# A change to a kernel

A Trainium2 kernel in Tile. Each change is traced through the code before it is run; then its result is given, and at the end why.

## The inputs

From the reference program:

~~~python
D_MODEL = 1024
BATCH = 1
SEQ = 512
DEPTH = 2
N_MIXERS = 2
EPS = 1e-6
BLOCK = 128
RET_HEADS = D_MODEL // 256
RET_DK = 256
RET_DV = 2 * RET_DK
RET_QK = RET_HEADS * RET_DK
RET_V = RET_HEADS * RET_DV
RET_IN = 2 * RET_QK + 2 * RET_V
ROPE_BASE = 10000.0
SB_HEADS = D_MODEL // 64
SB_DH = 64
SB_IN = 3 * SB_HEADS * SB_DH
D_FF = 2816
CONV_W = 3
kernel_name = "hybrid_retention_stickbreaking_convffn"
_drawn_inputs = setup_inputs
def setup_inputs(seed: int = 0) -> dict:
    key = jax.random.key(seed)
    ks = jax.random.split(key, 16)
    n_ret = (DEPTH + 1) // 2
    n_sb = DEPTH // 2
    nrm = lambda k, shape, fan_in: jax.random.normal(k, shape, jnp.float32) * fan_in ** -0.5
    gain = lambda k, shape: 1.0 + 0.02 * jax.random.normal(k, shape, jnp.float32)
    return {
        "x": jax.random.normal(ks[0], (BATCH, SEQ, D_MODEL), jnp.float32),
        "ret_norm": gain(ks[1], (n_ret, D_MODEL)),
        "ret_w_in": nrm(ks[2], (n_ret, D_MODEL, RET_IN), D_MODEL),
        "ret_w_out": nrm(ks[3], (n_ret, RET_V, D_MODEL), RET_V),
        "sb_norm": gain(ks[4], (n_sb, D_MODEL)),
        "sb_w_in": nrm(ks[5], (n_sb, D_MODEL, SB_IN), D_MODEL),
        "sb_w_out": nrm(ks[6], (n_sb, SB_HEADS * SB_DH, D_MODEL), SB_HEADS * SB_DH),
        "ffn_norm": gain(ks[7], (DEPTH, D_MODEL)),
        "ffn_w_up": nrm(ks[8], (DEPTH, D_MODEL, 2 * D_FF), D_MODEL),
        "ffn_conv_w": nrm(ks[9], (DEPTH, CONV_W, 2 * D_FF), CONV_W),
        "ffn_conv_b": 0.02 * jax.random.normal(ks[10], (DEPTH, 2 * D_FF), jnp.float32),
        "ffn_w_down": nrm(ks[11], (DEPTH, D_FF, D_MODEL), D_FF),
        "final_norm": gain(ks[12], (D_MODEL,)),
    }
def setup_inputs(seed=0):
    import zlib
    import numpy as np
    out = dict(_drawn_inputs(seed))
    spreads = {}
    factors = {'sb_norm': 5.093, 'ffn_norm': 3.006, 'ffn_conv_b': 3.062, 'final_norm': 2.89}
    for name, (base, spread) in spreads.items():
        noise = np.random.default_rng([zlib.crc32(name.encode()), seed]).standard_normal(out[name].shape)
        drawn = base * np.exp(spread * noise) if base else spread * noise
        out[name] = __import__('jax').numpy.asarray(drawn.astype(out[name].dtype))
    for name, factor in factors.items():
        out[name] = (out[name] * factor).astype(out[name].dtype)
    return out
~~~

## The kernel

This version passes the check below. Parts that the changes do not touch are left out, as marked.

~~~python
from contextlib import ExitStack
import numpy as np
import concourse.bass as bass
import concourse.tile as tile
from concourse import mybir
from concourse._compat import with_exitstack
F32 = mybir.dt.float32
F32R = mybir.dt.float32r
AF = mybir.ActivationFunctionType
ALU = mybir.AluOpType
AX = mybir.AxisListType
P = 128
D = 1024
S = 512
KD = D // P
NT = S // P
EPS = 1e-6
RH, DK, DV = 4, 256, 512
SBH, DH = 16, 64
NPAIR = SBH // 2
DFF = 2816
NF = DFF // P
CH = 1024
STAGES = (((0, 8), (8, 16), (16, 22)), ((0, 8), (8, 14), (14, 18)))
FAST = (2, 2)
# ... lines 26 to 31 stand in the diff
    def __init__(self, ctx, tc, t):
        self.tc, self.nc, self.t = tc, tc.nc, t
        self.const = ctx.enter_context(tc.tile_pool(name="const", bufs=1))
        self.wp = ctx.enter_context(tc.tile_pool(name="wp", bufs=1))
        self.ap = ctx.enter_context(tc.tile_pool(name="ap", bufs=1))
# ... lines 37 to 45 stand in the diff
    def phase(self, which):
        if self.pp is not None:
# ... lines 48 to 66 stand in the diff
        return self.pt.tile([P, cols], F32, tag="att", bufs=4, name=self.name("att"))
    def psum(self, tag, bufs):
        return self.pt.tile([P, S], F32, tag=tag, bufs=bufs, name=self.name(tag))
    def one(self, cols=S):
        return self.pt.tile([P, cols], F32, tag="one", bufs=1, name=self.name("one"))
    def split(self, src, tag, cols=S, scale=None):
        nc = self.nc
        hi, lo = self.sb(tag[0], cols, F32R), self.sb(tag[1], cols, F32R)
        if scale is None:
            nc.scalar.copy(hi, src)
            nc.vector.tensor_sub(lo, src, hi.bitcast(F32))
        else:
# ... lines 79 to 96 stand in the diff
    def mm3(self, out, a, b, start, stop):
        mm = self.nc.tensor.matmul
        mm(out, a[0], b[0], start=start, stop=False)
        mm(out, a[0], b[1], start=False, stop=False)
        mm(out, a[1], b[0], start=False, stop=stop)
    def wchunk(self, name, i, cols=CH):
        return self.chunk(self.t[name][i][:, :cols], cols)
    def first4(self, name, load=False):
        ps = [self.att() for _ in range(4)]
        for k in range(KD):
# ... lines 107 to 113 stand in the diff
            for m in range(4):
                c = slice(m * P, (m + 1) * P)
                self.mm3(ps[m], (w[0][:, c], w[1][:, c]), self.xs[k], k == 0, k == KD - 1)
        return ps
    def proj(self, w, xs, out=None):
        ps = self.acc() if out is None else out
        n = len(xs)
        for k in range(n):
            c = slice(k * P, (k + 1) * P)
            self.mm3(ps, (w[0][:, c], w[1][:, c]), xs[k], k == 0, k == n - 1)
        return ps
    def out_proj(self, name, base, ys, last):
        for _ in self.out_proj_steps(name, base, ys, last):
            pass
    def out_proj_steps(self, name, base, ys, last):
        n = len(ys)
        for c in range(4):
            w = self.wchunk(name, base + c, n * 256)
            for mm in range(2):
                ps = self.acc()
                for k in range(n):
                    s = slice(k * 256 + mm * P, k * 256 + mm * P + P)
                    self.mm3(ps, (w[0][:, s], w[1][:, s]), ys[k], k == 0, k == n - 1)
                    yield
                self.add_to_x(2 * c + mm, ps, last)
    def add_to_x(self, m, ps, last):
        self.nc.vector.tensor_add(self.x[m], self.x[m], ps)
# ... lines 141 to 151 stand in the diff
            self.sq = self.sb("rr")
            nc.scalar.activation(self.sq, self.x[0], AF.Square)
        else:
            q = self.sb("tt")
            nc.scalar.activation(q, self.x[m], AF.Square)
            nc.vector.tensor_add(self.sq, self.sq, q)
    def rsqrt(self, sq, n, tag):
        nc = self.nc
        hl = self.split(sq, ("tt", "tt"))
        ps = self.one()
        for i in range(2):
            nc.tensor.matmul(ps, self.ones, hl[i], start=i == 0, stop=i == 1)
        rt = self.sb("tt")
        nc.scalar.activation(rt, ps, AF.Sqrt, scale=1.0 / n, bias=self.eps)
        r = self.sb(tag)
        nc.vector.reciprocal(r, rt)
        return r
    def token_major_r(self):
        nc = self.nc
        d = self.sb("tt")
        d3 = d.rearrange("p (a b) -> p a b", a=NT)
        for i in range(NT):
            nc.vector.tensor_mul(d3[:, i], self.r[:, i * P : (i + 1) * P], self.ident)
        rc = self.const.tile([P, NT], F32, tag="rc", bufs=2, name=self.name("rc"))
        nc.vector.tensor_reduce(rc, d3, axis=AX.X, op=ALU.add)
        return rc
    def setup(self):
        nc, t = self.nc, self.t
        c = lambda n, cols, dt=F32: self.const.tile([P, cols], dt, name=n)
        self.vec = c("vec", t["vec"].shape[1])
        nc.scalar.dma_start(self.vec[:, : 5 * KD], t["vec"][:, : 5 * KD])
        self.x = [c(f"x{m}", S) for m in range(KD)]
# ... lines 184 to 187 left out
        nc.scalar.activation(c("table", 1), self.eps, AF.Sqrt)
        self.gate = c("gate", 1)
        self.diag = c("diag", S)
        nc.vector.memset(self.diag, 0.0)
        warm = self.one()
        for i in range(WARM):
            nc.tensor.matmul(warm[:, :HALF], self.ones.bitcast(F32), self.diag[:, :HALF], start=i == 0, stop=i == WARM - 1)
        self.ident = self.diag[:, S - P :]
        nc.gpsimd.affine_select(
# ... lines 197 to 246 stand in the diff
            lo = min(j * P, S - 256)
            n = S - lo
            ps = self.att()
            if j == NT - 1:
                for i in range(2):
                    nc.tensor.matmul(ps[:, :P], tail[2 + i], tail[i], start=i == 0, stop=i == 1)
                pj = self.sb("pp")
                nc.vector.tensor_mul(pj[:, :P], ps[:, :P], dec[:, P : 2 * P])
                out.append((S - P, P, [pj[:, :P]]))
                break
            for i in range(2):
                a = [x[:, j * P : (j + 1) * P] for x in k[i]]
                self.mm3(ps[:, :n], a, [x[:, lo:] for x in q[i]], i == 0, i == 1)
            pj = self.sb("tt")
            nc.vector.tensor_mul(pj[:, :n], ps[:, :n], dec[:, P - j * P + lo : P - j * P + lo + n])
            hi, lw = self.sb("pp", S, F32R), self.sb("pp", S, F32R)
            nc.scalar.copy(hi[:, :n], pj[:, :n])
# ... lines 264 to 270 stand in the diff
            o = self.att()
            for j, (lo, n, pj) in enumerate(p):
                a = [x[:, m * P : (m + 1) * P] for x in v[j]]
                if j < NT - 1:
# ... lines 275 to 281 stand in the diff
                q = self.sb("tt")
# ... lines 283 to 327 stand in the diff
            ps = self.proj(self.wchunk(f"up{l}", f - 2 - 2 * (f // NF)), self.xs)
        u, c = self.sb("tt"), self.sb("tt")
        b = 5 * KD + (l * 2 * NF + f) * 4
        w = [self.vec[:, b + i : b + i + 1] for i in range(4)]
        nc.vector.tensor_mul(u, ps, self.r)
        nc.scalar.activation(c, u, AF.Identity, scale=w[2], bias=w[3])
# ... lines 334 to 340 stand in the diff
        nc.scalar.activation(g, g, AF.Silu)
        if f % 2 == 0:
            self.pair = self.sb("ar", 8 * Q)
        y = self.pair[:, 6 * Q :] if f % 2 == 0 else self.pair[:, 4 * Q : 6 * Q]
        nc.vector.tensor_mul(y, g, v)
        if f >= STAGES[l][FAST[l] - 1][1]:
            if f % 2 == 0:
                self.two = self.sb("oh", 7 * Q, F32R), self.sb("ol", 7 * Q, F32R)
            hi, lo = [x[:, f % 2 * S : (f % 2 + 1) * S] for x in self.two]
            nc.scalar.copy(hi, y)
            nc.vector.tensor_sub(lo, y, hi.bitcast(F32))
            return hi, lo
        if f % 2 == 0:
            return None
        part = lambda i, n=1: self.pair[:, i * Q : (i + n) * Q]
        two = lambda x: x.rearrange("p (a q) -> p a q", a=2)
        x12 = part(7)
        nc.vector.tensor_sub(two(part(self.T3, 2)), two(part(self.X22, 2)), x12[:, None].broadcast_to([P, 2, Q]))
        nc.vector.scalar_tensor_tensor(part(self.T2), part(self.T1), -1.0, part(self.X22), op0=ALU.mult, op1=ALU.subtract)
        nc.vector.scalar_tensor_tensor(part(self.T4), part(self.T2), -1.0, part(self.X21), op0=ALU.mult, op1=ALU.subtract)
        hi, lo = self.sb("oh", 7 * Q, F32R), self.sb("ol", 7 * Q, F32R)
        nc.scalar.copy(hi, part(0, 7))
        nc.vector.tensor_sub(lo, part(0, 7), hi.bitcast(F32))
        return hi, lo
    def down(self, l, a, s, last):
        lo, hi = STAGES[l][s]
        for m in range(KD):
            w = self.wchunk(f"down{l}_{s}", m, (hi - lo) * P)
            self.add_to_x(m, self.proj(w, a[lo:hi]), last)
    def quarter(self, out, w, p, ops, n, start):
        mm, nk = self.nc.tensor.matmul, len(ops)
        for k, op in enumerate(ops):
            c, o = slice((nk * p + k) * P, (nk * p + k + 1) * P), slice(n * Q, (n + 1) * Q)
            a, b = [x[:, c] for x in w], [x[:, o] for x in op]
            for i, (ai, bi) in enumerate(((0, 0), (0, 1), (1, 0))):
# ... lines 376 to 433 stand in the diff
        self.phase("ffn")
        for f in range(NF):
            a.append(self.ffn_act(l, f, first[2 * f : 2 * f + 2] if f < 2 else (None, None)))
            if f == 1:
                self.swap_pool()
            if s < 2 and f == STAGES[l][s][1] + 1:
                lo, hi = STAGES[l][s]
                for half in range(2):
                    self.fast_down(l, s, a[lo + 1 : hi : 2], half)
# ... lines 443 to 449 stand in the diff
        heads = [[], []]
        for i in range(2):
            if first:
                ps = first[i]
            else:
                w = self.wchunk("sqk", 2 * p + i - 4)
                ps = self.acc()
                for k in range(KD):
                    c = slice(k * P, (k + 1) * P)
                    self.mm3(ps, (w[0][:, c], w[1][:, c]), self.xs[k], k == 0, k == KD - 1)
                    yield
            x = self.sb("tt")
            nc.vector.tensor_mul(x, ps, self.r)
            hl = self.sb("hl", 2 * S, F32R)
            nc.scalar.copy(hl[:, :S], x)
            nc.vector.tensor_sub(hl[:, S:], x, hl[:, :S].bitcast(F32))
            move = lambda to, of: nc.gpsimd.dma_start(to, of)
            if i == 0:
                q = self.sb("sq", 2 * S, F32R)
                for e in range(2):
                    own = slice(e * DH, e * DH + DH)
                    for a in range(2):
                        move(q[a * DH : a * DH + DH, e * S : e * S + S], hl[own, a * S : a * S + S])
                    heads[e].append(q[:, e * S : e * S + S])
            else:
                for e in range(2):
                    k = self.sb("sk", 2 * S, F32R)
                    for a in range(2):
                        move(k[a * DH : a * DH + DH], hl[e * DH : e * DH + DH])
                    heads[e] += [k[:, :S], k[:, S:]]
        out.append(heads)
    def sb_v(self, c, out):
# ... lines 482 to 488 stand in the diff
                xs = [x[:, i * P : (i + 1) * P] for x in self.xs[k]]
                self.mm3(ps, xs, [x[:, s] for x in w[k // 4]], k == 0, k == KD - 1)
                if k % 2:
                    yield
            v = out[c // 2 * NT + i][:, c % 2 * HALF : (c % 2 + 1) * HALF]
            self.nc.scalar.activation(v, ps, AF.Copy, scale=self.rc[:, i : i + 1])
    def sb_weights(self, qk, i, e):
        nc = self.nc
        n = (i + 1) * P
        nz = max(n, 256)
        q, kh, kl = qk[e]
        z = self.psum("z", 2)
        for m, k in enumerate((kh, kl)):
            nc.tensor.matmul(z[:, :nz], q[:, i * P : (i + 1) * P], k[:, :nz], start=m == 0, stop=m == 1)
        sg, bt = self.sg[i][e], self.sb("bt")
        nc.scalar.activation(sg[:, :n], z[:, :n], AF.Sigmoid, scale=-0.125)
        nc.scalar.activation(bt[:, :n], z[:, :n], AF.Sigmoid, scale=0.125)
        nc.vector.tensor_tensor_scan(
            sg[:, :n][:, ::-1], sg[:, :n][:, ::-1], self.diag[:, S - n :][:, ::-1],
            0.0, op0=ALU.mult, op1=ALU.max,
        )
        nc.vector.tensor_mul(bt[:, :n], bt[:, :n], sg[:, 1 : n + 1])
        return bt
    ROW = S - P
    def sb_transpose(self, i, bt, aT):
        nc = self.nc
        n = (i + 1) * P
        tp = self.psum("tp", 2)
        for j in range(i + 1):
            nc.tensor.transpose(tp[:, j * P : (j + 1) * P], bt[:, j * P : (j + 1) * P], self.ident)
        to = aT[:, i * P : i * P + (i + 1) * self.ROW].rearrange("p (j q) -> p j q", q=self.ROW)[:, :, :P]
# ... lines 520 to 528 left out
    def stick_breaking(self):
        nc = self.nc
        first = self.first4("sfirst")
        qk, v, os = [], [], []
        self.rc = self.token_major_r()
# ... lines 534 to 540 left out
        for _ in self.sb_v(0, v):
            pass
        self.swap_pool()
        steps = [(p, i, e) for p in range(NPAIR) for i in reversed(range(NT)) for e in range(2)]
        wt, fill = {}, iter(())
        for t in range(len(steps) + 2):
# ... lines 547 to 555 left out
            if t % 8 == 1 and t > 8:
                o = self.one()
                self.sb_av(o, t // 8 - 1, v, aT)
                os.append(self.split(o, ("oo", "oo") if len(os) < 4 else ("xh", "xl")))
            if 1 <= t <= len(steps):
                if t % 8 == 1:
                    aT = [self.sb("at", (NT + 1) * self.ROW) for _ in range(2)]
                self.sb_transpose(steps[t - 1][1], wt.pop(t - 1), aT[steps[t - 1][2]])
        for _ in fill:
            pass
        self.swap_pool()
        self.out_proj("sout3", 0, os[4:7], None)
        w = self.wchunk("sout1", 0)
        for m in range(KD):
            ps = self.acc()
            c = slice(m * P, (m + 1) * P)
            self.mm3(ps, (w[0][:, c], w[1][:, c]), os[7], True, True)
            self.add_to_x(m, ps, 3)
    def sb_fill(self, p, qk, v, os):
        if p < 6 and p % 2 == 0:
            yield from self.sb_v(p // 2 + 1, v)
        if p < 6:
            yield from self.sb_qk(p + 2, qk)
        if p == 6:
            self.sout = self.out_proj_steps("sout", 0, os[:4], None)
        if p >= 6:
            for _ in range(16 if p == 6 else 99):
                if next(self.sout, 0) == 0:
                    break
# ... lines 585 to 591 stand in the diff
            c, squares = slice(half * HALF, (half + 1) * HALF), [sq]
            for m in range(KD):
                self.final_sum(m, c, a, w, squares, os)
                next(done, None)
            done = self.final_norm(c, squares, os)
        for _ in done:
            pass
    def final_sum(self, m, c, a, w, squares, os):
        nc = self.nc
        ps, x = self.att(), self.x[m][:, c]
        n = NF - TAIL
        for k in range(n):
            s = slice((m % 2 * n + k) * P, (m % 2 * n + k + 1) * P)
            self.mm3(ps[:, c], [x[:, s] for x in w[m // 2]], [x[:, c] for x in a[TAIL + k]], k == 0, k == n - 1)
        nc.vector.tensor_add(x, x, ps[:, c])
        q = self.sb("tt") if m else squares[0]
        nc.scalar.activation(q[:, c], x, AF.Square)
        if 0 < m < KD - 2:
            nc.vector.tensor_add(squares[0][:, c], squares[0][:, c], q[:, c])
        elif m:
            squares.append(q)
        if m:
            self.final_gain(m - 1, c, os)
    def final_gain(self, m, c, os):
        o = os[m // 2][:, m % 2, c] if m < KD - 2 else os[m - 3][:, 0, c]
        g = self.vec[:, 4 * KD + m : 4 * KD + m + 1]
        self.nc.scalar.activation(o, self.x[m][:, c], AF.Copy, scale=g)
    def final_norm(self, c, squares, os):
        nc = self.nc
        stat = self.acc()
        for i, q in enumerate(squares):
# ... lines 623 to 625 left out
        r = self.sb("tt")
        nc.scalar.activation(r[:, c], stat[:, c], AF.Sqrt, scale=1.0 / D, bias=self.eps)
        nc.vector.reciprocal(r[:, c], r[:, c])
        self.final_gain(KD - 1, c, os)
        yield
        m = 0
        for i, o in enumerate(os):
            n = o.shape[1]
            o = o[:, :, c]
            nc.vector.tensor_mul(o, o, r[:, None, c].broadcast_to([P, n, HALF]))
            eng = nc.sync if i % 2 else nc.scalar
            eng.dma_start(self.t["out"][:, m : m + n, c], o)
            m += n
            yield
    def run(self):
        self.setup()
        self.retention()
        self.ffn(0, 2)
# ... lines 644 to 649 stand in the diff
def _rows(w, nk, cols):
    k, m = w.shape
    return w.reshape(nk, P, m // cols, cols).transpose(2, 1, 0, 3).reshape(m // cols, P, nk * cols)
def _blocks(w, nk, cols):
    return np.concatenate([_rows(w[i : i + nk * P], nk, cols) for i in range(0, w.shape[0], nk * P)])
def _token_major(w):
    return np.concatenate(
        [
            w[:, c * S : (c + 1) * S].reshape(4, 2, P, S).transpose(0, 2, 1, 3).reshape(4, P, 2 * S)
            for c in range(w.shape[1] // S)
# ... lines 660 to 667 stand in the diff
            ffn_norm, ffn_w_up, ffn_conv_w, ffn_conv_b, ffn_w_down, final_norm):
    f = np.float32
    a = {}
    a["xT"] = x[0].T.reshape(KD, P, S)
    taps = np.concatenate([ffn_conv_w, ffn_conv_b[:, None]], axis=1)
    taps = taps.reshape(2, 4, 2 * NF, P).transpose(3, 0, 2, 1).reshape(P, -1)
    norms = [_columns(v) for v in (ret_norm[0], ffn_norm[0], ffn_norm[0], sb_norm[0], ffn_norm[1], final_norm)]
    a["vec"] = np.concatenate([norms[0], norms[1], norms[3], norms[4], norms[5], taps], axis=1)
    w = ret_w_in[0]
    q, k = w[:, : RH * DK], w[:, RH * DK : 2 * RH * DK]
# ... lines 678 to 684 stand in the diff
    qk = np.concatenate([np.concatenate([m[:, p * P : (p + 1) * P] for m in (q, k)], 1) for p in range(NPAIR)], 1)
    a["sfirst"] = qk[:, :S].reshape(KD, P, S)
    a["sqk"] = _rows(qk[:, S:], KD, P)
    a["sv"] = v.reshape(2, 4, P, 4, HALF).transpose(3, 0, 2, 1, 4).reshape(8, P, CH)
    w = sb_w_out[0]
    a["sout"], a["sout3"], a["sout1"] = _rows(w[:512], 4, 256), _rows(w[512:896], 3, 256), w[None, 896:]
    for l in range(2):
        g, v = ffn_w_up[l][:, :DFF], ffn_w_up[l][:, DFF:]
        first = [m[:, f * P : (f + 1) * P] for f in range(2) for m in (g, v)]
        a[f"ufirst{l}"] = np.concatenate(first, 1).reshape(KD, P, S)
        a[f"up{l}"] = _rows(np.concatenate([g[:, 2 * P :], v[:, 2 * P :]], 1), KD, P)
        for s, (lo, hi) in enumerate(STAGES[l]):
            w = ffn_w_down[l][lo * P : hi * P]
            if s < FAST[l]:
                a[f"fast{l}_{s}"] = _quarters(w, (hi - lo) // 2)
            else:
                a[f"down{l}_{s}"] = _rows(w, hi - lo, P)
    n = NF - TAIL
    w = ffn_w_down[1][TAIL * P :].reshape(n, P, n, KD // n, P)
    a["tail"] = w.transpose(2, 1, 3, 0, 4).reshape(n, P, CH)
    freq = np.power(f(10000.0), -np.arange(0, DK, 2, dtype=f) / f(DK)).astype(f)
    ang = (freq[:, None] * np.arange(S, dtype=f)[None, :]).astype(f)
    a["cos"], a["sin"] = np.cos(ang), np.sin(ang)
    log_g = np.log(f(1.0) - np.exp2(f(-5.0) - np.arange(RH, dtype=f))).astype(f)
    diff = np.arange(-P, S, dtype=f)[None, :] - np.arange(P, dtype=f)[:, None]
    dec = np.exp(np.maximum(diff, f(0.0))[None] * log_g[:, None, None]) * f(DK**-0.5)
    a["decay"] = np.where(diff[None] >= 0, dec, f(0.0)).astype(f)
# ... lines 712 to 724 left out
~~~

## The check

Each version is built for the chip and then run in the instruction-level simulator with its race detector on. The run must end, and the outputs must be finite and agree with the reference within bounds. A version can fail by a data race, a semaphore race, a deadlock, NaN or inf, wrong values, a read of memory that it has not written, or a refusal by the build. The simulator fills memory that was never written with NaN and refuses most reads of bytes that still belong to an earlier tile. Tile gives a tile its slot at its first write; tiles of one tag take their slots in the order in which the code first writes them, while other ready work may be reordered; a deadlock over slots is found when the kernel is built. The race detector takes semaphore waits and drains, with what follows from them, as order. Queue order serves between TensorE's matmuls and transposes, except in the row-tile case below; on another engine it does not order a compute instruction's write after an earlier compute instruction's read, whatever the distance. It also counts as data races, when nothing orders them, two engines on one PSUM bank and 32-partition quadrant, reads included; two matmuls from different row tiles of one tiling mode into one bank and quadrant; and two Pool instructions in which different Q7 cores both read or both write the same 16 partitions, the cores being counted from each operand's start partition. A wait on an engine's compute instruction covers its earlier compute instructions. Most reads of SBUF or PSUM bytes last written under another tensor's name are refused, padding included.

## Change 1, to the kernel above

~~~diff
--- before.py
+++ after.py
@@ -26,6 +26,11 @@
 TAIL = 18
 Q = S // 2
 HALF = S // 2
+ORDER = (
+    ("fg", 0, 1), ("fqk", 0, 1), ("fv", 0, 2), ("fg", 1, 1), ("fqk", 1, 1), ("fg", 2, 1), ("fqk", 2, 1),
+    ("fv3", 0, 1), ("fg", 3, 1), *((f"fast{l}_{s}", 0, 2) for l in range(2) for s in range(FAST[l])),
+)
+SUMS = {n for n, _, _ in ORDER}
 WARM = 4
 FILL = (4, 2, 4, 2, 4, 2, 2, 2)
 class Kernel:
@@ -37,9 +42,11 @@
         self.dp = ctx.enter_context(tc.tile_pool(name="dp", bufs=1, space=bass.MemoryType.DRAM))
         self.ps = ctx.enter_context(tc.tile_pool(name="ps", bufs=1, space=bass.MemoryType.PSUM))
         self.n = 0
-        self.pp = None
+        self.pp = self.xpool = None
+        self.tiles = dict.fromkeys(("raw", "hi", "lo"), 0)
         self.att_pool()
         self.phase("ret")
+        self.operands()
     def att_pool(self):
         self.pa = self.tc.tile_pool(name=self.name("pa"), bufs=1, space=bass.MemoryType.PSUM, reuse_waits="tile")
         self.pt = self.pa.__enter__()
@@ -48,19 +55,35 @@
             self.pp.__exit__(None, None, None)
             self.pp = None
         if which:
+            self.now = which
             self.pp = self.tc.tile_pool(name=self.name(which), bufs=1, reuse_waits="tile")
             self.ph = self.pp.__enter__()
+    def operands(self, open=True):
+        if self.xpool is not None:
+            self.xpool.__exit__(None, None, None)
+        if open:
+            self.xpool = self.tc.tile_pool(name=self.name("xs"), bufs=1, side="right", reuse_waits="tile")
+            self.xp = self.xpool.__enter__()
     def swap_pool(self):
         self.pa.__exit__(None, None, None)
         self.att_pool()
     def name(self, s):
         self.n += 1
         return f"{s}_{self.n}"
-    BUFS = {"xh": 8, "xl": 8, "tt": 8, "rr": 2}
-    PHASE = {"qk": 8, "vv": 8, "yy": 16, "pp": 8, "cs": 4, "ar": 2, "oh": 5, "ol": 5, "sq": 2, "sk": 4, "hl": 1, "bt": 2, "at": 2, "oo": 8}
+    BUFS = {"tt": 8, "rr": 2}
+    OPERANDS = {"xh": 8, "xl": 8, "xo": 8}
+    PHASE = {"qk": 8, "vv": 6, "vr": 4, "tl": 1, "yy": 12, "pp": 7, "tr": 2, "dc": 1, "ar": 2, "oh": 5, "ol": 5,
+             "sq": 2, "sk": 4, "hl": 1, "bt": 2, "at": 2, "oo": 8, "sv": 8}
     def sb(self, tag, cols=S, dt=F32):
-        pool, bufs = (self.ap, self.BUFS) if tag in self.BUFS else (self.ph, self.PHASE)
+        pool, bufs = (self.ap, self.BUFS) if tag in self.BUFS else (self.xp, self.OPERANDS) if tag in self.OPERANDS else (self.ph, self.PHASE)
         return pool.tile([P, cols], dt, tag=tag, bufs=bufs[tag], name=self.name(tag))
+    RING = {"raw": (3, 2), "hi": (4, 1), "lo": (4, 1)}
+    def ring(self, tag, dt):
+        a, b = self.RING[tag]
+        i = self.tiles[tag]
+        self.tiles[tag] = (i + 1) % (a if self.now == "ret" else a + b)
+        pool, tag, n = (self.wp, tag, a) if i < a else (self.ph, tag + "+", b)
+        return pool.tile([P, CH], dt, tag=tag, bufs=n, name=self.name(tag[:3]))
     def acc(self, cols=S):
         return self.ps.tile([P, cols], F32, tag="acc", bufs=3, name=self.name("acc"))
     def att(self, cols=S):
@@ -79,18 +102,10 @@
             nc.scalar.activation(hi, src, AF.Copy, scale=scale)
             nc.vector.scalar_tensor_tensor(lo, src, scale, hi.bitcast(F32), op0=ALU.mult, op1=ALU.subtract)
         return hi, lo
-    def raw(self):
-        return self.wp.tile([P, CH], F32, tag="raw", bufs=5, name=self.name("raw"))
     def chunk(self, c, cols=CH):
         nc = self.nc
-        raw = self.raw()
-        nc.sync.dma_start(raw[:, :cols], c)
-        return self.parts(raw, cols)
-    def parts(self, raw, cols=CH):
-        nc = self.nc
-        hi = self.wp.tile([P, CH], F32R, tag="hi", bufs=5, name=self.name("hi"))
-        lo = self.wp.tile([P, CH], F32R, tag="lo", bufs=5, name=self.name("lo"))
-        raw, hi, lo = raw[:, :cols], hi[:, :cols], lo[:, :cols]
+        raw, hi, lo = (self.ring(*x)[:, :cols] for x in (("raw", F32), ("hi", F32R), ("lo", F32R)))
+        nc.sync.dma_start(raw, c)
         nc.scalar.copy(hi, raw)
         nc.vector.tensor_sub(lo, raw, hi.bitcast(F32))
         return hi, lo
@@ -107,7 +122,7 @@
             w = self.wchunk(name, k, S)
             if load:
                 self.nc.sync.dma_start(self.x[k], self.t["xT"][k])
-                self.norm_split(k, 0)
+                self.norm_split(k, 0, ("yy", "yy") if k < 6 else ("vr", "vr"))
                 self.norm_sum(k)
             if k == (KD - 1 if load else KD // 2):
                 self.r = self.rsqrt(self.sq, D, "rr")
@@ -141,11 +156,11 @@
         if last is not None:
             self.norm_split(m, last)
             self.norm_sum(m)
-    def norm_split(self, m, which):
+    def norm_split(self, m, which, tags=("xh", "xl")):
         if m == 0:
             self.xs = []
         g = self.vec[:, which * KD + m : which * KD + m + 1]
-        self.xs.append(self.split(self.x[m], ("xh", "xl"), scale=g))
+        self.xs.append(self.split(self.x[m], tags, scale=g))
     def norm_sum(self, m):
         nc = self.nc
         if m == 0:
@@ -197,50 +212,150 @@
             out=self.ident, in_=self.ident, compare_op=ALU.not_equal, fill=1.0, base=0,
             pattern=[[-1, P]], channel_multiplier=1,
         )
-    def rope(self, p1, p2, tail):
-        nc = self.nc
-        a, b, e, f = (self.sb("tt") for _ in range(4))
-        nc.vector.tensor_mul(a, p1, self.cos)
-        nc.vector.tensor_mul(e, p1, self.sin)
-        nc.vector.tensor_mul(b, p2, self.sin)
-        nc.vector.tensor_mul(f, p2, self.cos)
+    T3, T1, T2, T4, X21, X22, X11 = range(7)
+    def seven(self, name, i, product, add, x, z, n=1):
+        w = [[self.t[name][c][q] for c in range(i, i + n)] for q in range(4)]
+        s1, s2, s3, s4 = ([self.sums[name][c][q] for c in range(i, i + n)] for q in range(4))
+        product(x, w[0], self.X11, True)
+        add(0, 0, x, 1, True)
+        product(z, s1, self.T1, True)
+        add(1, 1, z, -1, True)
+        product(x, s2, self.T2, False)
+        add(0, 1, x, 1, True)
+        y = [self.acc() for _ in range(2)]
+        product(y, w[1], self.X21, True)
+        add(0, 0, y, 1, False)
+        product(x, s3, self.T3, False)
+        add(1, 1, x, -1, False)
+        product(z, s4, self.X22, False)
+        add(0, 1, z, 1, False)
+        product(x, w[3], self.T4, False)
+        add(1, 0, x, -1, True)
+    def feature_rows(self, name, i, ops, x, z, add):
+        cols = 2 * len(ops) * P
+        def product(to, w, n, start):
+            w = self.chunk(w[0], cols)
+            for p in range(2):
+                self.quarter(to[p], w, p, ops, n, start)
+        self.seven(name, i, product, add, x, z)
+    def feature_tiles(self, name, i):
+        nc = self.nc
+        out = [self.sb("tt") for _ in range(4)]
+        def add(row, half, of, sign, first):
+            for p in range(2):
+                to = out[2 * p + row][:, half * Q : half * Q + Q]
+                if first:
+                    nc.scalar.activation(to, of[p][:, :Q], AF.Copy, scale=float(sign))
+                else:
+                    (nc.vector.tensor_add if sign > 0 else nc.vector.tensor_sub)(to, to, of[p][:, :Q])
+        x, z = ([self.att() for _ in range(2)] for _ in range(2))
+        self.feature_rows(name, i, self.ops, x, z, add)
+        return out
+    def token_rows(self, name, i, n, cols, out):
+        nc = self.nc
+        def product(to, w, q, start):
+            for c, chunk in enumerate(w):
+                w = self.chunk(chunk)
+                nk = CH // cols
+                for a in range(2):
+                    for k in range(nk):
+                        o = slice(q * Q + a * P, q * Q + a * P + P)
+                        op, b = [x[:, o] for x in self.ops[c * nk + k]], [x[:, k * cols : (k + 1) * cols] for x in w]
+                        for j, (ai, bi) in enumerate(((0, 0), (0, 1), (1, 0))):
+                            nc.tensor.matmul(
+                                to[a][:, :cols], op[ai], b[bi], start=start and c + k + j == 0,
+                                stop=c == n - 1 and k == nk - 1 and j == 2, skip_group_check=not start,
+                            )
+        def add(row, half, of, sign, first):
+            for a in range(2):
+                to, ps = out[row][2 * half + a], of[a][:, :cols]
+                if first:
+                    nc.scalar.activation(to, ps, AF.Copy, scale=float(sign))
+                else:
+                    (nc.vector.tensor_add if sign > 0 else nc.vector.tensor_sub)(to, to, ps)
+        x, z = ([self.att() for _ in range(2)] for _ in range(2))
+        self.seven(name, i, product, add, x, z, n)
+    def weight_sums(self):
+        nc, tc, t = self.nc, self.tc, self.t
+        self.sums = {n: {} for n in SUMS}
+        gate = nc.gpsimd.tensor_copy(self.gate, self.x[KD - 1][:, :1])
+        with tc.issue_after(getattr(gate, "ins", gate)):
+            for name, first, n in ORDER:
+                w, cs = t[name], range(first, first + n)
+                cols = w.shape[3]
+                d = {
+                    c: [
+                        self.dp.tile([P, cols + 16], F32, tag=f"{name}_{c}_{i}", bufs=1, name=self.name("sum"))[:, :cols]
+                        for i in range(4)
+                    ]
+                    for c in cs
+                }
+                self.sums[name].update(d)
+                s = lambda c, i: d[c][i]
+                for to, of in ((0, 2), (2, 0), (0, 3), (2, 2), (1, -1), (1, 0), (3, -2), (3, 1)):
+                    for c in cs:
+                        if (to, of) in ((0, 3), (2, 2), (1, 0), (3, 1)):
+                            nc.gpsimd.dma_start(s(c, to), w[c][of], accum_op=ALU.add)
+                        else:
+                            nc.gpsimd.dma_start(s(c, to), w[c][of] if of >= 0 else s(c, -1 - of))
+    def rope(self, p1, p2, cos, sin, tail, own=False):
+        nc = self.nc
+        a, e, b = (self.sb("tt") for _ in range(3))
+        f = p2 if own else self.sb("tt")
+        nc.vector.tensor_mul(a, p1, cos)
+        nc.vector.tensor_mul(e, p1, sin)
+        nc.vector.tensor_mul(b, p2, sin)
+        nc.vector.tensor_mul(f, p2, cos)
         nc.vector.tensor_sub(a, a, b)
         nc.vector.tensor_add(e, e, f)
         out = [self.split(a, ("qk", "qk")), self.split(e, ("qk", "qk"))]
         for x, y in zip(tail, (a, e)):
             nc.scalar.copy(x, y[:, S - P :])
         return out
-    def ret_qk(self, h, ps):
-        tail = self.sb("vv")
+    def ret_qk(self, h, first):
+        tail = self.sb("tl")
         tail = [tail[:, i * P : (i + 1) * P] for i in range(4)]
-        out = []
-        for i in range(2):
-            c = 4 * (h - 1) + 2 * i
-            x = ps[2 * i : 2 * i + 2] or [self.proj(self.wchunk("rqk", c + j), self.xs) for j in range(2)]
-            out.append(self.rope(*x, tail[2 * i : 2 * i + 2]))
-        return *out, tail
-    def token_major(self, name, base):
-        w = [self.wchunk(name, base + c) for c in range(4)]
+        cos, sin = (self.cos, self.sin) if h else first[4:]
+        x = first[:4] if h == 0 else self.feature_tiles("fqk", h - 1)
+        return *(self.rope(*x[2 * i : 2 * i + 2], cos, sin, tail[2 * i : 2 * i + 2], h > 0) for i in range(2)), tail
+    def ret_v0(self):
+        w = [self.wchunk("rv", c) for c in range(4)]
+        out, rc = [], self.token_major_r()
         for i in range(NT):
             ps = self.acc()
             for k in range(KD):
                 hl = [x[:, (k % 2) * S : (k % 2 + 1) * S] for x in w[k // 2]]
                 xs = [x[:, i * P : (i + 1) * P] for x in self.xs[k]]
                 self.mm3(ps, xs, hl, k == 0, k == KD - 1)
-            yield i, ps
-    def ret_v(self, h):
-        out = []
-        for i, ps in self.token_major("rv", 4 * h):
-            rc = self.rc[:, i : i + 1]
             if i < NT - 1:
-                out.append(self.split(ps, ("vv", "vv"), scale=rc))
+                out.append(self.split(ps, ("vv", "vv"), scale=rc[:, i : i + 1]))
             else:
-                out.append([self.sb("vv")])
-                self.nc.scalar.activation(out[i][0], ps, AF.Copy, scale=rc)
+                out.append([self.sb("vr")])
+                self.nc.scalar.activation(out[i][0], ps, AF.Copy, scale=rc[:, i : i + 1])
         return out
+    def ret_split(self, v):
+        return [self.split(x, ("vv", "vv")) for x in v[:-1]] + [v[-1:]]
+    def ret_operands(self):
+        nc, self.ops = self.nc, []
+        for j in range(KD // 2):
+            x = [self.sb("tt") for _ in range(4)]
+            for i in range(2):
+                k = 2 * j + i
+                nc.vector.scalar_tensor_tensor(x[i], self.x[k], self.vec[:, k : k + 1], self.r, op0=ALU.mult, op1=ALU.mult)
+            (x11, x12), (x21, x22), (t3, t1), (t2, t4) = ((a[:, :Q], a[:, Q:]) for a in x)
+            nc.vector.tensor_sub(t1, x11, x12)
+            nc.vector.tensor_sub(t3, x22, x12)
+            nc.vector.scalar_tensor_tensor(t2, t1, -1.0, x22, op0=ALU.mult, op1=ALU.subtract)
+            nc.vector.scalar_tensor_tensor(t4, t2, -1.0, x21, op0=ALU.mult, op1=ALU.subtract)
+            hi, lo = (self.sb("xo", 7 * Q, F32R) for _ in range(2))
+            for i, a in enumerate((x[2], x[3], x[1], x11)):
+                c = slice(2 * i * Q, min(2 * i + 2, 7) * Q)
+                nc.scalar.copy(hi[:, c], a)
+                nc.vector.tensor_sub(lo[:, c], a, hi[:, c].bitcast(F32))
+            self.ops.append((hi, lo))
     def ret_scores(self, h, q, k, tail):
         nc = self.nc
-        dec = self.sb("cs", S + P)
+        dec = self.sb("dc", S + P)
         nc.sync.dma_start(dec, self.t["decay"][h])
         out = []
         for j in range(NT):
@@ -264,7 +379,7 @@
             nc.vector.tensor_sub(lw[:, :n], pj[:, :n], hi[:, :n].bitcast(F32))
             out.append((lo, n, (hi[:, :n], lw[:, :n])))
         return out
-    def ret_av(self, h, v, p):
+    def ret_av(self, v, p):
         nc = self.nc
         os, s = [], self.sb("rr")
         for m in range(4):
@@ -275,7 +390,8 @@
                     self.mm3(o[:, lo:], a, pj, j == 0, False)
                 else:
                     nc.tensor.matmul(o[:, lo:], a[0], pj[0], start=False, stop=True)
-            os.append(o)
+            os.append(self.sb("yy"))
+            nc.scalar.copy(os[m], o)
             if m == 0:
                 nc.scalar.activation(s, o, AF.Square)
             else:
@@ -283,45 +399,64 @@
                 nc.scalar.activation(q, o, AF.Square)
                 nc.vector.tensor_add(s, s, q)
         r = self.rsqrt(s, DV, "tt")
+        for o in os:
+            nc.vector.tensor_mul(o, o, r)
+        return os
+    def ret_y(self, h, os):
+        nc = self.nc
         out = []
-        for o in os:
-            y = self.sb("yy" if h < RH - 1 else "tt")
-            nc.vector.tensor_mul(y, o, r)
-            out.append(y)
-        return out
-    def ret_y(self, h, os):
-        nc = self.nc
-        out = []
-        for m, o in enumerate(os):
-            ps = self.proj(self.wchunk("rg", 4 * h + m), self.xs)
-            g = self.sb("tt")
-            nc.vector.tensor_mul(g, ps, self.r)
+        for g, o in zip(self.feature_tiles("fg", h), os):
             nc.scalar.activation(g, g, AF.Silu)
             nc.vector.tensor_mul(g, g, o)
-            out.append(self.split(g, ("yy", "yy")))
+            out.append(self.split(g, ("yy", "yy") if h < RH - 1 else ("qk", "qk")))
         return out
     def retention(self):
         nc, t = self.nc, self.t
         first = self.first4("rfirst", load=True)
-        self.cos, self.sin = self.sb("cs", S + P)[:, :S], self.sb("cs", S + P)[:, :S]
+        self.cos, self.sin = self.sb("tr"), self.sb("tr")
         nc.sync.dma_start(self.cos, t["cos"])
         nc.sync.dma_start(self.sin, t["sin"])
         nc.sync.dma_start(self.vec[:, 5 * KD :], t["vec"][:, 5 * KD :])
-        nc.vector.tensor_mul(self.cos, self.cos, self.r)
-        nc.vector.tensor_mul(self.sin, self.sin, self.r)
-        self.rc = self.token_major_r()
+        for x in (self.cos, self.sin):
+            first.append(self.sb("pp"))
+            nc.vector.tensor_mul(first[-1], x, self.r)
         self.weight_sums()
-        y = None
-        for h in range(RH):
-            q, k, tail = self.ret_qk(h, first if h == 0 else [])
-            v = self.ret_v(h)
-            if 0 < h < RH - 1:
-                self.out_proj("rout", 4 * (h - 1), y, None)
-            p = self.ret_scores(h, q, k, tail)
-            o = self.ret_av(h, v, p)
-            last, y = y, self.ret_y(h, o)
-        self.out_proj("rout", 4 * (RH - 2), last, None)
-        self.out_proj("rout", 4 * (RH - 1), y, 1)
+        def out_proj(steps, n):
+            for _ in range(8 * n):
+                next(steps, None)
+        def out_steps(h, y, last=None):
+            return self.out_proj_steps("rout", 4 * h, y, last)
+        qk = self.ret_qk(0, first)
+        v = self.ret_v0()
+        self.ret_operands()
+        y = self.ret_y(0, self.ret_av(v, self.ret_scores(0, *qk)))
+        qk = self.ret_qk(1, None)
+        steps = out_steps(0, y)
+        out_proj(steps, 2)
+        v = [[self.sb(tag) for _ in range(NT)] for tag in ("pp", "vr")]
+        self.token_rows("fv", 0, 2, S, v)
+        v1 = self.ret_split(v[0])
+        out_proj(steps, 2)
+        y = self.ret_y(1, self.ret_av(v1, self.ret_scores(1, *qk)))
+        steps = out_steps(1, y)
+        out_proj(steps, 1)
+        qk = self.ret_qk(2, None)
+        out_proj(steps, 3)
+        v1 = self.ret_split(v[1])
+        y = self.ret_y(2, self.ret_av(v1, self.ret_scores(2, *qk)))
+        steps = out_steps(2, y)
+        out_proj(steps, 1)
+        qk = self.ret_qk(3, None)
+        out_proj(steps, 1)
+        v = [self.sb("pp") for _ in range(NT)]
+        self.token_rows("fv3", 0, 1, HALF, [[x[:, r * HALF : (r + 1) * HALF] for x in v] for r in range(2)])
+        v1 = self.ret_split(v)
+        out_proj(steps, 1)
+        y = self.ret_y(3, self.ret_av(v1, self.ret_scores(3, *qk)))
+        out_proj(steps, 1)
+        self.operands()
+        for _ in out_steps(3, y, 1):
+            pass
     def up(self, l, f, ps=None):
         nc = self.nc
         if ps is None:
@@ -334,7 +469,6 @@
         for i in (1, 2):
             nc.vector.scalar_tensor_tensor(c[:, i:], u[:, : S - i], w[2 - i], c[:, i:], op0=ALU.mult, op1=ALU.add)
         return c
-    T3, T1, T2, T4, X21, X22, X11 = range(7)
     def ffn_act(self, l, f, ps):
         nc = self.nc
         g, v = self.up(l, f, ps[0]), self.up(l, NF + f, ps[1])
@@ -376,58 +510,13 @@
                 mm(out[:, :Q], a[ai], b[bi], start=start and k + i == 0, stop=k == nk - 1 and i == 2,
                    skip_group_check=not start)
     def fast_down(self, l, s, ops, half):
-        nc, t = self.nc, self.t[f"fast{l}_{s}"][half]
-        cols = 2 * len(ops) * P
-        w11, w12, w22 = t[0], t[1], t[3]
-        s1, s2, s3, s4 = (d[half] for d in self.sums[l, s])
-        first, second = slice(0, Q), slice(Q, S)
-        x = [self.psum("x", 2) for _ in range(2)]
-        z = [self.psum("z", 2) for _ in range(2)]
-        def product(to, w, n, start=False):
-            w = self.chunk(w, cols)
+        nc = self.nc
+        def add(row, half_t, of, sign, first):
             for p in range(2):
-                self.quarter(to[p], w, p, ops, n, start)
-        def add(row, tokens, of, sign=1):
-            for p in range(2):
-                x = self.x[4 * half + 2 * p + row][:, tokens]
+                x = self.x[4 * half + 2 * p + row][:, half_t * Q : half_t * Q + Q]
                 (nc.vector.tensor_add if sign > 0 else nc.vector.tensor_sub)(x, x, of[p][:, :Q])
-        product(x, w11, self.X11, True)
-        add(0, first, x)
-        product(z, s1, self.T1, True)
-        add(1, second, z, -1)
-        product(x, s2, self.T2)
-        add(0, second, x)
-        y = [self.acc() for _ in range(2)]
-        product(y, w12, self.X21, True)
-        add(0, first, y)
-        product(x, s3, self.T3)
-        add(1, second, x, -1)
-        product(z, s4, self.X22)
-        add(0, second, z)
-        product(x, w22, self.T4)
-        add(1, first, x, -1)
-    def weight_sums(self):
-        nc, tc, t = self.nc, self.tc, self.t
-        self.sums = {}
-        gate = nc.gpsimd.tensor_copy(self.gate, self.r[:, :1])
-        gate = getattr(gate, "ins", gate)
-        with tc.issue_after(gate):
-            for l in range(2):
-                for s in range(FAST[l]):
-                    cols = t[f"fast{l}_{s}"].shape[3]
-                    v = [[None] * 2 for _ in range(4)]
-                    for half in range(2):
-                        for i in range(4):
-                            d = self.dp.tile([P, cols + 16], F32, tag=f"s{l}{s}{i}{half}", bufs=1, name=self.name("sum"))
-                            v[i][half] = d[:, :cols]
-                    self.sums[l, s] = v
-                    for to, of, add in ((0, 2, 0), (2, 0, 0), (0, 3, 1), (2, 2, 1), (1, None, 0), (1, 0, 1), (3, None, 0), (3, 1, 1)):
-                        for half in range(2):
-                            w = t[f"fast{l}_{s}"][half][of] if of is not None else v[0 if to == 1 else 1][half]
-                            if add:
-                                nc.gpsimd.dma_start(v[to][half], w, accum_op=ALU.add)
-                            else:
-                                nc.gpsimd.dma_start(v[to][half], w)
+        x, z = ([self.psum(tag, 2) for _ in range(2)] for tag in "xz")
+        self.feature_rows(f"fast{l}_{s}", half, ops, x, z, add)
     def ffn(self, l, last):
         a, s = [], 0
         first = self.first4(f"ufirst{l}")
@@ -443,7 +532,8 @@
                 s += 1
         self.swap_pool()
         self.down(l, a, s, last)
-        self.phase("sb" if last is not None else None)
+        if last is not None:
+            self.phase("sb")
         return a
     def sb_qk(self, p, out, first=None):
         nc = self.nc
@@ -482,7 +572,7 @@
         w = [self.wchunk("sv", 2 * c + a) for a in range(2)]
         for i in range(NT):
             if c % 2 == 0:
-                out.append(self.sb("vv"))
+                out.append(self.sb("sv"))
             ps = self.acc()[:, :HALF]
             for k in range(KD):
                 s = slice(k % 4 * HALF, k % 4 * HALF + HALF)
@@ -585,7 +675,7 @@
                 yield
     def final(self, a):
         w = [self.wchunk("tail", c) for c in range(NF - TAIL)]
-        sq, os = self.sb("rr"), [self.raw().rearrange("p (m s) -> p m s", m=2) for _ in range(3)]
+        sq, os = self.sb("rr"), [self.ring("raw", F32).rearrange("p (m s) -> p m s", m=2) for _ in range(3)]
         os += [self.sb("xh").rearrange("p (m s) -> p m s", m=1) for _ in range(2)]
         done = iter(())
         for half in range(2):
@@ -644,6 +734,8 @@
         self.stick_breaking()
         self.final(self.ffn(1, None))
         self.pa.__exit__(None, None, None)
+        self.phase(None)
+        self.operands(False)
 @with_exitstack
 def hybrid_trunk_kernel(ctx: ExitStack, tc: tile.TileContext, t):
     Kernel(ctx, tc, t).run()
@@ -660,8 +752,14 @@
         ]
     )
 def _quarters(w, nk):
-    w = w.reshape(nk, 2, P, 2, 2, 2, P)
-    return w.transpose(3, 5, 1, 2, 4, 0, 6).reshape(2, 4, P, 2 * nk * P)
+    n = w.shape[1] // (4 * P)
+    w = w.reshape(nk, 2, P, n, 2, 2, P)
+    return w.transpose(3, 5, 1, 2, 4, 0, 6).reshape(n, 4, P, 2 * nk * P)
+def _token_quarters(w):
+    cols = w.shape[1] // 2
+    nk = CH // cols
+    w = w.reshape(KD // 2 // nk, nk, 2, P, 2, cols)
+    return w.transpose(0, 4, 2, 3, 1, 5).reshape(-1, 4, P, CH)
 def _columns(v):
     return np.asarray(v).reshape(-1, P).T
 def _layout(x, ret_norm, ret_w_in, ret_w_out, sb_norm, sb_w_in, sb_w_out,
@@ -678,7 +776,8 @@
     v, g = w[:, 2 * RH * DK : 2 * RH * DK + RH * DV], w[:, 2 * RH * DK + RH * DV :]
     qk = np.concatenate([np.concatenate([m[:, h * DK : (h + 1) * DK] for m in (q, k)], 1) for h in range(RH)], 1)
     a["rfirst"] = qk[:, :S].reshape(KD, P, S)
-    a["rqk"], a["rv"], a["rg"] = _rows(qk[:, S:], KD, P), _token_major(v), _rows(g, KD, P)
+    a["fqk"], a["fg"], a["rv"] = _quarters(qk[:, S:], KD // 2), _quarters(g, KD // 2), _token_major(v[:, :DV])
+    a["fv"], a["fv3"] = _token_quarters(v[:, DV : 3 * DV]), _token_quarters(v[:, 3 * DV :])
     a["rout"] = _blocks(ret_w_out[0], 4, 256)
     w = sb_w_in[0]
     q, k, v = w[:, :D], w[:, D : 2 * D], w[:, 2 * D :]
~~~

### Trace

1. Hunks in diff order.
   - ORDER and SUMS name the weight groups whose sums are built.
   - `__init__` adds a right-side operand pool, and `ring` replaces the fixed five raw/hi/lo buffers (3/4/4 in `wp`, the rest in later phase pools).
   - PHASE changes: `vv` 8 to 6, new `vr` 4, `tl` 1, `yy` 16 to 12, `pp` 8 to 7, new `tr`, `dc`, `sv`. xh/xl move to the operand pool, with `xo` beside them.
   - `chunk` uses the ring. `first4` splits into `yy`/`vr`. `norm_split` takes tags.
   - `seven`, `feature_rows`, `feature_tiles`, `token_rows` and a new `weight_sums` are added. `rope`, `ret_qk`, `ret_v0`, `ret_split` and `ret_operands` are new or rewritten.
   - `ret_av` copies its outputs to `yy`. `ret_y` uses feature tiles. `retention` is unrolled, with `out_proj_steps` interleaved.
   - `fast_down` goes through `seven`. `sb_v` uses `sv`, `final` uses the ring, and the host layouts change.

2. Space in the ret phase, in bytes.
   - Before: wp 61440, ap 53248, ph 40×2048 + 4×2560 = 92160; sum 206848.
   - After: wp 11×4096 = 45056; ap 10×2048 = 20480; xo 8×7168 = 57344. ph has (8+6+4+1+12+7+2)×2048 = 81920, plus dc 2560 = 84480. Sum 207360, which is 512 more.
   - Visible constants: x 16384, vec 392×4 = 1568, diag 2048, ones about 512 and small tiles, near 20.7 KB. The total is about 228.0 KB against the 229376 active bytes per partition that the Trainium skill's SBUF page gives. That page also subtracts 16 KiB of descriptor scratch, but the passing version's 227.5 KB already exceeds what would remain. About 1.3 KB of the active bytes is left before any descriptor scratch, so it appears to fit; part of `setup` is left out.

3. Does the Strassen-like scheme survive the rewrite? `ret_operands` unpacks `(t3, t1), (t2, t4)` from x[2], x[3] and copies x[2], x[3], x[1], x11 to offsets 0, 2Q, 4Q, 6Q. That is T3 T1 T2 T4 X21 X22 X11, matching `range(7)`. In `seven`, the first writes are (0,0), (1,1), (0,1), (1,0), each with first=True exactly once. `_quarters` orders column blocks as 4n+2p+row, matching `out[2 * p + row]`. The values agree.

4. Startup slots: `("yy", "yy") if k < 6 else ("vr", "vr")` uses 12 yy and 4 vr, exactly the buffers. In `ret_v0` the i = 3 `self.sb("vr")` is a fifth vr tile. Its writer reads `ps`, whose matmuls are the last readers of xs[6], so the slot frees before that write; closed by `nc.scalar.activation(out[i][0], ps, ...)`.

5. tt in `rope` with own=True: four feature tiles plus a, e, b make 7 of 8, with `f = p2` in place after b has read p2. This fits. qk takes 2×2×2 = 8 tiles of 8. In yy, `os` 4 plus y 8 is 12; head 3 sends its y to qk, freed after the scores. This also fits.

6. acc: a suspended `out_proj_steps` can hold one tile, and `y = [self.acc() for _ in range(2)]` takes two more; three buffers suffice.

7. How far does each generator run? Each c yields 2×4 = 8 times, 32 over four c. The yield stands before `self.add_to_x(2 * c + mm, ps, last)`. Head 0 gets 16+16 = 32 calls of next, head 1 gets 8+24, head 2 gets 8×4. After the 32nd call the generator stands at the yield of c=3, mm=1, k=3, and `steps` is then rebound. So `add_to_x(7, ...)` is never issued for heads 0, 1 and 2, and x[7] lacks three heads' contributions. Only head 3's loop runs to its end. If the kernel ran, its values would be wrong.

8. Now pp, cut to 7.
   - Head 0: the two scaled cos/sin tiles are dead after `rope`, and v's last block is in vr. The scores take hi and lw for j = 0, 1, 2 (6 tiles) and `pj = self.sb("pp")` at j = 3, so 7. This fits.
   - Head 1: `v = [[self.sb(tag) for _ in range(NT)] for tag in ("pp", "vr")]` puts four v tiles in pp. `ret_split(v[0])` copies three to vv and returns `[v[-1:]]`, so the fourth pp tile itself is the j = 3 operand of `ret_av`. It lives until the m = 3 matmul.
   - Demand is therefore 1 + 6 + 1 = 8 against 7. After hi/lw of j = 2 all seven slots are held, and the j = 3 `pj` has none.

9. Could reordering free a slot first? Three things would free one: v[0][3] after its m = 3 read, or any hi/lw after its m = 3 matmul. Those m = 3 matmuls need `o = self.att()` for m = 3.
   - att has 4 buffers. The j = 3 score tile `ps` holds one until `nc.vector.tensor_mul(pj[:, :P], ps[:, :P], ...)` runs, which is the very write that lacks a slot.
   - o for m = 0, 1, 2 takes the other three. Each is released only after its copy and square, which follow its j = 3 matmul, which reads `pj`.
   - So o for m = 3 gets no bank, the j = 0..2 matmuls of m = 3 cannot be placed, no pp tile is released, and `pj` waits.
   - The cycle is pj → pp slot → m = 3 matmuls → att bank → pj. Running m = 1 and m = 2 ahead does not break it, and att first writes keep code order, so m = 3 cannot overtake.

10. Is the score tile perhaps outside att? `ps = self.att()` stands before the `if j == NT - 1` test, so it is in att. Head 3 repeats the pattern with `v = [self.sb("pp") for _ in range(NT)]`. Head 2 takes v from vr and is free of it.

11. Remaining places.
    - `operands()` swaps xo for xh/xl before `out_steps(3, y, 1)` writes xh; xo's last reader, `fg` of head 3, was issued earlier.
    - The ffn phase adds 16384 of ring but sheds more elsewhere.
    - The DRAM sums are written before they are accumulated, through tracked tiles.
    - Nothing there is met earlier.

12. Weighing: the slot cycle at head 1 holds on every schedule and is met while the kernel is built. The lost `add_to_x(7)` would give wrong values but only after a build that completes. The forecast is a deadlock over the pp and att slots.

Verdict before the run: it deadlocks (chance of passing: 4 in 100).

### Result

The version deadlocked.

~~~text
DeadlockException: Deadlock detected!
Tile dc_546_2703 (needed by I-2704, InstDMACopy from kernel.py::359) is waiting for a slot of tag 'dc' of pool 'ret_2' (bufs=1); all of that tag's slots are held by dc_403_1901.
Tile vv_540_2691 (needed by I-2693, InstTensorCopy from kernel.py::99) is waiting for a slot of tag 'vv' of pool 'ret_2' (bufs=6); all of that tag's slots are held by vv_387_1821, vv_388_1822, vv_389_1825, vv_390_1826, vv_391_1829, vv_392_1830.
Tile att_427_1994 (needed by I-1995, InstMatmult from kernel.py::114) is waiting for a slot of tag 'att' of pool 'pa_1' (bufs=4); all of that tag's slots are held by att_416_1942, att_419_1948, att_421_1962, att_424_1978.
Tile pp_417_1945 (needed by I-1946, InstTensorTensor from kernel.py::369) is waiting for a slot of tag 'pp' of pool 'ret_2' (bufs=7); all of that tag's slots are held by pp_334_1544, pp_406_1912, pp_407_1913, pp_410_1925, pp_411_1926, pp_414_1938, pp_415_1939.
Tile hi_461_2196 (needed by I-2199, InstTensorCopy from kernel.py::109) is waiting for a slot of tag 'hi' of pool 'wp' (bufs=4); all of that tag's slots are held by hi_444_2034, hi_447_2066, hi_450_2098, hi_458_2164.
Tile raw_488_2325 (needed by I-2328, InstDMACopy from kernel.py::108) is waiting for a slot of tag 'raw' of pool 'wp' (bufs=3); all of that tag's slots are held by raw_460_2195, raw_463_2227, raw_474_2283.
If the tiles on a line above must be live at the same time, raise bufs= for their tag or give some of them another tag.
  line 819, in kernel: with tile.TileContext(nc) as tc:
~~~

## Trying a fix

Steps 8 and 9 hold: `pp_417_1945` is the j = 3 `pj`, the seven `pp` tiles listed are `pp_334_1544` and six scores, and `att_427_1994` is m = 3. It needs a slot outside `pp`. Step 7's lost `add_to_x` for x[7] is mended too.

~~~diff
--- before.py
+++ after.py
@@ -150,6 +150,8 @@
                     s = slice(k * 256 + mm * P, k * 256 + mm * P + P)
                     self.mm3(ps, (w[0][:, s], w[1][:, s]), ys[k], k == 0, k == n - 1)
-                    yield
+                    if k < n - 1:
+                        yield
                 self.add_to_x(2 * c + mm, ps, last)
+                yield
     def add_to_x(self, m, ps, last):
         self.nc.vector.tensor_add(self.x[m], self.x[m], ps)
@@ -366,5 +368,5 @@
                 for i in range(2):
                     nc.tensor.matmul(ps[:, :P], tail[2 + i], tail[i], start=i == 0, stop=i == 1)
-                pj = self.sb("pp")
+                pj = self.sb("tt")
                 nc.vector.tensor_mul(pj[:, :P], ps[:, :P], dec[:, P : 2 * P])
                 out.append((S - P, P, [pj[:, :P]]))
~~~

Heads 1 and 3 now need one v block plus six score tiles, seven of seven in `pp`. The j = 3 tile shares the eight `tt` slots with short-lived squares, and at most a few are live there. No bytes are added. Each projection still yields 32 times, but the last sum is added before its yield. An error in the rewritten products or the tight space could still show. Chance of passing: 77 in 100.

The patched version passed the check.

The run confirms that the build ends and the check passes; the patched version was not run on a chip. It cures the deadlock and restores x[7]'s sums, giving up one of eight `tt` slots during `ret_av`. Neither hunk was tested alone. By count the `yy` tag would also take `pj`, in head 3 only because `pj` is free before the fourth of `os` is written; this was not run. "Each projection still yields 32 times" holds only at n = 4: `sout3`, with n = 3, yields 24 times.

## Why change 1 failed

The deciding rule, from the code's `bufs` and the message, is that a tag's slots must cover all tiles live together when none can be freed first. Before the change the fourth value tile sat in `vv`, and `pp` had 8 slots for the 7 score tiles. For the sums of x[7] the rule is Python's: code after a generator's last `yield` runs only on one more `next`, and the earlier loop always ran the generator out.

The trace in hindsight. Steps 8 and 9 decided it.

Step 11 is false in "sheds more elsewhere": `wp` falls from 15 to 11 tiles, 4 × 4096 = 16384 bytes, exactly what the ring adds in the ffn phase, and the 32768 bytes of xh/xl only move pool.

Step 7's second fault recounts correctly: 32 yields, 32 calls, the last `add_to_x` never reached for heads 0 to 2. Its words "`steps` is then rebound" are false for head 2, whose generator is only never advanced again; the effect is the same. The fault was never run by itself, since the failing version was not built; the patched version issues the add before the last yield.

Step 2 leaned on left-out setup lines; the patched version adds no bytes and passed, so the space does suffice. Step 10's repeat in head 3 was not reached in the failing build, and the same `pj` line covers it.

To carry over. When a change cuts a tag's `bufs` or gives the tag a new, long-lived user, count the tiles live together at each use, and check whether the accesses that free a slot need a second tag whose holders wait on the first.
